# A change to a kernel

A Trainium2 kernel in raw Bass. Each change is traced through the code before it is run; then its result is given, and at the end why.

## The inputs

From the reference program:

~~~python
D_MODEL = 1024
BATCH = 1
SEQ = 512
DEPTH = 1
CHUNK = 64
NORM_EPS = 1e-6
N_HEADS_A = 4
HEAD_DIM_A = 128
KEY_DIM_A = N_HEADS_A * HEAD_DIM_A
VAL_DIM_A = N_HEADS_A * HEAD_DIM_A
CONV_WIDTH = 4
CONV_DIM = 2 * KEY_DIM_A + VAL_DIM_A
N_Q_HEADS_B = 8
N_KV_HEADS_B = 2
GQA_GROUP = N_Q_HEADS_B // N_KV_HEADS_B
HEAD_DIM_B = 64
Q_DIM_B = N_Q_HEADS_B * HEAD_DIM_B
KV_DIM_B = N_KV_HEADS_B * HEAD_DIM_B
WINDOW = 128
WINDOW_CHUNKS = WINDOW // CHUNK
IN_PROJ_WIDTHS = (CONV_DIM, VAL_DIM_A, N_HEADS_A, N_HEADS_A, Q_DIM_B, KV_DIM_B, KV_DIM_B, D_MODEL, D_MODEL)
IN_PROJ_DIM = sum(IN_PROJ_WIDTHS)
N_EXPERT_GROUPS = 4
EXPERTS_PER_GROUP = 4
N_EXPERTS = N_EXPERT_GROUPS * EXPERTS_PER_GROUP
TOP_K_IN_GROUP = 2
D_FF_EXPERT = 256
kernel_name = "hybrid_deltanet_swa_hmoe_block"
_drawn_inputs = setup_inputs
def setup_inputs(seed: int = 0) -> dict:
    key = jax.random.key(seed)
    ks = jax.random.split(key, 20)
    f32 = jnp.float32
    L = DEPTH
    def dense(k, shape, fan_in):
        return jax.random.normal(k, shape, f32) * fan_in ** -0.5
    def gain(k, shape):
        return 1.0 + 0.02 * jax.random.normal(k, shape, f32)
    dt = jnp.exp(jax.random.uniform(ks[5], (L, N_HEADS_A), f32, jnp.log(1e-3), jnp.log(1e-1)))
    return {
        "x": jax.random.normal(ks[0], (BATCH, SEQ, D_MODEL), f32),
        "norm_mix_w": gain(ks[1], (L, D_MODEL)),
        "w_in": dense(ks[2], (L, D_MODEL, IN_PROJ_DIM), D_MODEL),
        "conv_w": dense(ks[3], (L, CONV_WIDTH, CONV_DIM), CONV_WIDTH),
        "a_log": jnp.log(jax.random.uniform(ks[4], (L, N_HEADS_A), f32, 1.0, 16.0)),
        "dt_bias": dt + jnp.log(-jnp.expm1(-dt)),
        "delta_norm_w": gain(ks[6], (L, HEAD_DIM_A)),
        "sinks": 0.5 * jax.random.normal(ks[7], (L, N_Q_HEADS_B), f32),
        "w_out_a": dense(ks[8], (L, VAL_DIM_A, D_MODEL), VAL_DIM_A),
        "w_out_b": dense(ks[9], (L, Q_DIM_B, D_MODEL), Q_DIM_B),
        "w_out": dense(ks[10], (L, D_MODEL, D_MODEL), D_MODEL),
        "norm_ffn_w": gain(ks[11], (L, D_MODEL)),
        "w_router_group": dense(ks[12], (L, D_MODEL, N_EXPERT_GROUPS), D_MODEL),
        "b_router_group": 0.01 * jax.random.normal(ks[13], (L, N_EXPERT_GROUPS), f32),
        "w_router_expert": dense(ks[14], (L, D_MODEL, N_EXPERTS), D_MODEL),
        "b_router_expert": 0.01 * jax.random.normal(ks[15], (L, N_EXPERTS), f32),
        "w_gate": dense(ks[16], (L, N_EXPERTS, D_MODEL, D_FF_EXPERT), D_MODEL),
        "w_up": dense(ks[17], (L, N_EXPERTS, D_MODEL, D_FF_EXPERT), D_MODEL),
        "w_down": dense(ks[18], (L, N_EXPERTS, D_FF_EXPERT, D_MODEL), D_FF_EXPERT),
        "norm_final_w": gain(ks[19], (D_MODEL,)),
    }
def setup_inputs(seed=0):
    import zlib
    import numpy as np
    out = dict(_drawn_inputs(seed))
    spreads = {}
    factors = {'norm_mix_w': 2.678,
     'delta_norm_w': 12.297,
     'sinks': 64.0,
     'b_router_group': 54.081,
     'b_router_expert': 38.696,
     'norm_final_w': 8.067,
     'norm_ffn_w': 8.0}
    for name, (base, spread) in spreads.items():
        noise = np.random.default_rng([zlib.crc32(name.encode()), seed]).standard_normal(out[name].shape)
        drawn = base * np.exp(spread * noise) if base else spread * noise
        out[name] = __import__('jax').numpy.asarray(drawn.astype(out[name].dtype))
    for name, factor in factors.items():
        out[name] = (out[name] * factor).astype(out[name].dtype)
    return out
~~~

## The kernel

This version passes the check below. Parts that the changes do not touch are left out, as marked.

~~~python
from contextlib import ExitStack
import numpy as np
import concourse.bass as bass
from concourse import mybir
F32 = mybir.dt.float32
F32R = mybir.dt.float32r
ALU = mybir.AluOpType
ACT = mybir.ActivationFunctionType
AX = mybir.AxisListType
P = 128
D = 1024
S = 512
KT = D // P
TT = S // P
# ... lines 15 to 24 left out
NE = NG * EG
# ... lines 26 to 33 left out
C_GB = C_GA + D
U = 2048
RING = 2
# ... lines 37 to 41 left out
Z_ITEMS = KEYS_A // P
SIDE_ITEMS = 2 * (U_BRANCH - U_SIDE)
CONV_ITEMS = CONV // P
# ... lines 45 to 49 left out
KIND_G, KIND_U, KIND_D = 0, 1, 2
OVER = 2 * S // P - 1
UNITS = NE + OVER
SEQ = [0, 1, 2, 3]
# ... lines 54 to 57 left out
UH = U // 2
# ... lines 59 to 61 left out
def build(nc, a, out):
    ctx = ExitStack()
    cursor = [16512]
    def at(name, shape, dt, offset):
        return nc.alloc_sbuf_tensor_at(name, shape, dt, offset=offset)
# ... lines 67 to 72 left out
    with ctx:
        def sem(name):
            return ctx.enter_context(nc.semaphore(name))
        raw = [new(f"w_raw{i}", [P, U]) for i in range(RING)]
        whi = [new(f"w_hi{i}", [P, U], F32R) for i in range(RING)]
        wlo = [new(f"w_lo{i}", [P, U], F32R) for i in range(RING)]
        r_g = region(4 * 3 * 4 * S)
        r_h = region(4 * 2 * KT * S)
        h_hi = at("h_hi", [P, KT, S], F32R, r_h)
        h_lo = at("h_lo", [P, KT, S], F32R, r_h + 4 * KT * S)
        m_hi = at("merged_hi", [P, KT, S], F32R, r_h)
        m_lo = at("merged_lo", [P, KT, S], F32R, r_h + 4 * KT * S)
# ... lines 85 to 93 left out
        r_x = region(4 * TT * D)
        x = at("x_T", [P, TT, D], F32, r_x)
        gt = [at(f"gates_F{j}", [P, 4, S], F32, o) for j, o in enumerate((r_x, r_x + 8192, r_g + 16384, r_g))]
        r_o = region(4 * TT * D + 64)
        ob_hi = at("oB_hi", [P, 4, S], F32R, r_o)
        ob_lo = at("oB_lo", [P, 4, S], F32R, r_o + 4 * 4 * S)
        y = at("y_T", [P, TT, D], F32, r_x)
# ... lines 101 to 103 left out
        front = [at(f"row_sums{i}", [P, HA, P], F32, o) for i, o in enumerate((r_o + 8256, r_o + 10304, r_tmp, r_tmp + 2048))]
        dec_l = [at(f"decay_to_earlier{i}", [P, HA, P], F32, r_o + 12352 + 2048 * i) for i in range(2)]
        sq_kq = at("square_kq_T", [P, HA, P], F32, r_tmp + 12288)
        junk = at("square_junk", [P, D], F32, r_tmp)
        junk_f = at("square_junk_final", [P, D], F32, r_main)
# ... lines 109 to 123 left out
        pb = [at(f"probs{i}", [P, GRP, 2 * P], F32, o) for i, o in enumerate((r_x + 6144, r_tmp))]
# ... lines 125 to 140 left out
        eraw = [at(f"ew_raw{i}", [P, UH], F32, (r_g if i < 6 else r_b) + 4096 * (i % 6)) for i in range(EXPERT_RING)]
        gu_at = (r_main, ffn_raw)
        gu_hi = [at(f"gate_up_hi{i}", [P, 2, KT, FF], F32R, gu_at[i]) for i in range(2)]
        gu_lo = [at(f"gate_up_lo{i}", [P, 2, KT, FF], F32R, gu_at[i] + 16384) for i in range(2)]
        dn_hi = at("down_hi", [P, 2, D], F32R, ffn_raw + 32768)
        dn_lo = at("down_lo", [P, 2, D], F32R, ffn_raw + 40960)
        dn_hi_end = at("down_hi_last", [P, 2, D], F32R, gu_at[UNITS % 2])
        dn_lo_end = at("down_lo_last", [P, 2, D], F32R, gu_at[UNITS % 2] + 16384)
        tx = at("ffn_in_T", [P, TT, D], F32, r_h)
        hf = [at(f"residual_F{i}", [P, 4, S], F32, o) for i, o in enumerate((r_o, r_b + 8192))]
        junk_m = at("square_junk_ffn", [P, D], F32, ffn_raw + 8192)
        last_f = at("last_rows_F", [P, KT, P], F32, ffn_raw + 12288)
        xg = [at(f"unit_tokens{i}", [P, D], F32, r_h + 4096 * i) for i in range(2)]
        ot = [at(f"unit_out{i}", [P, D], F32, r_h + 8192 + 4096 * i) for i in range(2)]
        xs_hi = [at(f"unit_in_hi{i}", [P, KT, P], F32R, r_h + 16384 + 8192 * i) for i in range(2)]
        xs_lo = [at(f"unit_in_lo{i}", [P, KT, P], F32R, r_h + 20480 + 8192 * i) for i in range(2)]
        eg = at("gate_silu", [P, FF], F32, r_b + 8192)
        ea = [at(f"hidden_T{i}", [P, FF], F32, r_b + 9216 + 1024 * i) for i in range(2)]
        ea_hi = at("hidden_hi", [P, 2, P], F32R, r_tmp + 12288)
        ea_lo = at("hidden_lo", [P, 2, P], F32R, r_tmp + 13312)
        nfin = at("norm_final_b", [P, D], F32, r_tmp + 4096)
        nffn = at("norm_ffn_b", [P, D], F32, r_tmp + 8192)
        pair = [at(f"expert_rows{k}", [P, TT, D], F32, r_main + 16384 * k) for k in range(2)]
        out_t = at("out_T", [P, TT, D], F32, ffn_raw)
# ... lines 165 to 194 left out
        assert rt_at[0] <= r_o + 4 * TT * D + 64, rt_at[0] - r_o
# ... lines 196 to 202 left out
        invT = [at(f"inv_T{i}", [P, HA, P], F32, o) for i, o in enumerate((r_tmp + 12288, room))]
        mxs, nmx, esk, sms, den = ([at(f"{n_}{i}", [P, GRP], F32, room + 2048 + 64 * q + 32 * i) for i in range(2)]
                                   for q, n_ in enumerate(("score_max", "score_max_neg", "sink_term", "prob_sum", "prob_norm")))
        cols = new("small_cols", [P, 65])
        ssq = new("sum_squares", [P, TT])
        rst = new("rms_factor", [P, TT])
# ... lines 209 to 227 left out
        before = new("earlier_tokens", [P, P])
# ... lines 229 to 241 left out
        ridx = new("row_index", [P, UNITS + 1, 2], I32)
# ... lines 243 to 245 left out
        ps = [ctx.enter_context(nc.psum_tensor(f"bank{i}", [P, S], F32)) for i in range(8)]
        x_in = [sem(f"x_in{t}") for t in range(TT)]
        small_in = sem("small_in")
        raw_in = [sem(f"raw_in{i}") for i in range(RING)]
# ... lines 250 to 252 left out
        hi_done, lo_done = sem("w_hi_done"), sem("w_lo_done")
# ... lines 254 to 283 left out
        ffn_rooted = sem("ffn_root_inverted")
        rms_root, lg_ps = sem("ffn_rms_root"), sem("router_ps")
        rows_out = sem("ffn_rows_out")
# ... lines 287 to 289 left out
        ot_out = [sem(f"unit_rows_out{i}") for i in range(2)]
# ... lines 291 to 293 left out
        xt_ps, xs_hi_done, xs_lo_done = sem("unit_in_ps"), sem("unit_in_hi_done"), sem("unit_in_lo_done")
        gu_ps, gsilu, hid_done, hidt_ps = sem("gate_up_ps"), sem("gate_silu_done"), sem("hidden_done"), sem("hidden_F_ps")
        hid_hi, hid_lo, dn_ps, ot_done = sem("hidden_hi_done"), sem("hidden_lo_done"), sem("down_ps"), sem("unit_out_done")
        pair_in = [sem(f"expert_rows_in{t}") for t in range(TT)]
        tok_added = sem("y_added")
        pool_set = sem("gpsimd_set")
        IDENT_SET, CONSTS, DIST_SET, ROUTE_CONSTS, ZERO_SET, SUB_DONE = range(1, 7)
        choice_step = sem("choice_step")
        GD_IN, ED_IN, SEL_DONE, EXPERTS_KNOWN = range(1, 5)
# ... lines 303 to 308 stand in the diff
            if u < 6:
                c0 = P * CONV_ORDER[2 * u]
                return [(r, w_in[:, :, c0:c0 + 256])]
            if u < 8:
                q = w_in[:, :, C_QB:C_QB + HB * DB].rearrange("p k (g j c) -> p k j g c", g=KVB, j=GRP)
                return [(r[:, :, 128 * i + 64 * g:128 * i + 64 * g + 64], q[:, :, 2 * (u - 6) + i, g, :])
                        for i in range(2) for g in range(KVB)]
            if u < U_BRANCH:
# ... lines 317 to 319 left out
                elif v < 2:
# ... lines 321 to 329 left out
            return [(raw[u % RING][:, :].rearrange("p (k n) -> p k n", k=4),
# ... lines 331 to 333 left out
        def raw_value(u):
            return 16 * sum(unit_dmas(v) for v in range(u % RING, u + 1, RING))
# ... lines 336 to 348 left out
        def code_units(b):
            if b < EARLY:
                return ((0, 1), (1, 3), (4, 4), (8, 4), (12, 4))[b]
            return NE + 2 * (b - EARLY), min(2, UNITS - NE - 2 * (b - EARLY))
# ... lines 353 to 359 left out
        def out_count(n_, kh, t=TT - 1):
            return (TT + 1) * n_ + (t + 2 if kh else 1)
        def wait_used(eng, v):
            if v < U_SIDE:
                eng.wait_ge(proj_ps, 2 * (v + 1))
            elif v < U_BRANCH:
                eng.wait_ge(side_ps, 2 * (v - U_SIDE + 1))
            elif v < U_OUT:
# ... lines 368 to 371 left out
        for c in range(3 * UNITS):
            if c < 4:
                owner = c // 2
            elif c >= 3 * UNITS - 2:
                owner = c - 2 * UNITS
# ... lines 377 to 379 left out
                n = 2 * c + half
                LOADS.append((owner, n % EXPERT_RING))
        LOADS = [sum(1 for o, r in LOADS[:i + 1] if r == LOADS[i][1] and (SEQ[o] < NE) == (SEQ[LOADS[i][0]] < NE))
                 for i in range(len(LOADS))]
        def down_home(u):
# ... lines 385 to 390 stand in the diff
            if kind == KIND_G:
                c = 3 * u - 2 if u > 1 else 2 * u
            elif kind == KIND_U:
                c = 3 * u if u > 1 else 2 * u + 1
            else:
                c = 3 * u + 5 if u < UNITS - 2 else 3 * UNITS - (UNITS - u)
# ... lines 397 to 400 left out
        h_rows = nc.dram_tensor("ffn_rows", (S, D), F32)
        o_rows = nc.dram_tensor("expert_rows_hbm", (2 * S, D), F32)
# ... lines 403 to 407 left out
        kv_ = lambda r: r[:, :].rearrange("p (k n) -> p k n", k=KT)
# ... lines 409 to 421 left out
        def _(sp):
            for t in range(TT):
                sp.dma_start(x[:, t, :], a["x"][0, t * P:(t + 1) * P, :]).then_inc(x_in[t], 16)
            for u in range(UNITS_PRE):
                if u >= RING:
# ... lines 427 to 432 stand in the diff
                    for b in range(P // BLOCK):
                        bs = slice(BLOCK * b, BLOCK * (b + 1))
                        sp.dma_start(low_hbm[TT * HA * b:TT * HA * (b + 1), :].rearrange("c (i j) -> i c j", i=BLOCK),
                                     low[bs, :, :, bs].rearrange("p t h j -> p (t h) j")).then_inc(scratch_out, 16)
                    sp.wait_ge(scratch_out, 16 * (TT + P // BLOCK))
                    for half in range(2):
                        sp.dma_start(sub_l[64 * half:64 * half + 64, :, :].rearrange("p i j -> p (i j)"),
                                     low_hbm[:, :]).then_inc(low_in, 16)
                if u == U_SIDE + 3:
                    sp.wait_ge(pool_set, SUB_DONE)
                    for half in range(2):
                        for b in range(P // BLOCK):
                            c0 = BLOCK * b + HALF * half
                            p0 = 64 * half + TT * HA * b
                            sp.dma_start(inv_hbm[BLOCK * b:BLOCK * (b + 1), :, c0:c0 + HALF].rearrange("i c n -> c i n"),
                                         sub_x[p0:p0 + TT * HA, :, :]).then_inc(scratch_out, 16)
                    sp.wait_ge(scratch_out, 16 * (TT + 3 * (P // BLOCK)))
                    sp.wait_ge(front_done, TT)
                    sp.dma_start(inv[:, :, :, :].rearrange("p t h c -> p (t h) c"), inv_hbm[:, :, :]).then_inc(inv_in, 16)
                if u == U_SIDE + 4:
                    sp.dma_start(rw_raw[:, :, 0:NG], a["w_router_group"][0].rearrange("(k p) n -> p k n", k=KT)).then_inc(x2_in, 16)
                    sp.dma_start(rw_raw[:, :, NG:], a["w_router_expert"][0].rearrange("(k p) n -> p k n", k=KT)).then_inc(x2_in, 16)
                if u == 1:
                    sp.dma_start(ba_raw[:, :, :], w_in[:, :, C_BA:C_BA + 8]).then_inc(small_in, 16)
                    sp.dma_start(dtb[:, :], a["dt_bias"].to_broadcast([P, HA])).then_inc(small_in, 16)
                    sp.dma_start(alog[:, :], a["a_log"].to_broadcast([P, HA])).then_inc(small_in, 16)
                    sp.dma_start(sinkb[:, :], a["sinks"].to_broadcast([P, HB])).then_inc(small_in, 16)
                    sp.dma_start(brg[:, 0:NG], a["b_router_group"].to_broadcast([P, NG])).then_inc(small_in, 16)
                    sp.dma_start(brg[:, NG:], a["b_router_expert"].to_broadcast([P, NE])).then_inc(small_in, 16)
                    sp.wait_ge(pool_set, ZERO_SET)
                    for t in range(TT):
                        sp.dma_start(inv_hbm[:, HA * t:HA * (t + 1), :],
                                     sub_t[:, :, :].rearrange("p i c -> p (i c)").rearrange("p (h c) -> p h c", h=HA)).then_inc(scratch_out, 16)
            sp.wait_ge(mul_done, 16)
            sp.dma_start(y[:, :, :], a["x"][0].rearrange("(t p) d -> p t d", p=P)).then_inc(x2_in, 16)
            sp.dma_start(nfin[:, :], a["norm_final_w"].rearrange("(o d) -> o d", o=1).to_broadcast([P, D])).then_inc(x2_in, 16)
            sp.dma_start(nffn[:, :], a["norm_ffn_w"].to_broadcast([P, D])).then_inc(x2_in, 16)
            def load(kind, u):
                if SEQ[u] >= NE:
                    return
                for half in range(2):
                    slot, _, count = place(kind, u, half)
                    if count > EXPERT_RING:
                        sp.wait_ge(elo_done, count - EXPERT_RING)
                    src = (w_gate_v, w_up_v, w_down_v)[kind][SEQ[u]]
                    src = src[:, half, :] if kind == KIND_D else src[:, UH * half:UH * (half + 1)]
                    sp.dma_start(eraw[slot][:, :], src).then_inc(eraw_in[slot], 16)
            for u in range(2):
                load(KIND_G, u)
                load(KIND_U, u)
            for t in range(TT):
                if t < TT - 1:
                    sp.wait_ge(t_scaled, t + 1)
                else:
                    sp.wait_ge(choice_exp, ROW_SCALED)
                sp.dma_start(h_rows[t * P:(t + 1) * P, :], tx[:, t, :]).then_inc(rows_out, 16)
            for u in range(1, UNITS - 1):
                load(KIND_G, u + 1)
                load(KIND_D, u - 1)
                load(KIND_U, u + 1)
            load(KIND_D, UNITS - 2)
            load(KIND_D, UNITS - 1)
            sp.wait_ge(ot_out[(UNITS - 2) % 2], 16 * ((UNITS - 2) // 2 + 1))
            sp.wait_ge(ot_out[(UNITS - 1) % 2], 16 * ((UNITS - 1) // 2 + 1))
            sp.wait_ge(gu_ps, UNITS)
            for t in range(TT):
                for k in range(2):
                    sp.dma_start(pair[k][:, t, :], o_rows[S * k + t * P:S * k + (t + 1) * P, :]).then_inc(pair_in[t], 16)
            for t in range(TT):
                sp.wait_ge(fin_done, t + 1)
                sp.dma_start(out[0, t * P:(t + 1) * P, :], out_t[:, t, :]).then_inc(stored, 16)
            sp.wait_ge(stored, 16 * TT)
        @block.gpsimd
        def _(pool):
# ... lines 507 to 553 left out
            for j in range(BLOCK - 1):
# ... lines 555 to 557 left out
                ins = nc.gpsimd.tensor_tensor(sub_x[:, j + 1:, :], sub_x[:, j + 1:, :], sub_t[:, j + 1:, :], ALU.subtract)
# ... lines 559 to 562 left out
            def fetch(u):
# ... lines 564 to 567 left out
                nc.gpsimd.indirect_dma_start(
                    out=xg[u % 2][:, :], out_offset=None, in_=h_rows[:, :],
                    in_offset=bass.IndirectOffsetOnAxis(ap=ridx[:, c, 1:2], axis=0),
                    bounds_check=S - 1, oob_is_err=False).then_inc(xg_in[u % 2], 16)
            def load_extra(kind, u):
                if u >= UNITS or SEQ[u] < NE:
# ... lines 574 to 576 left out
                for half in range(2):
                    slot, _, count = place(kind, u, half)
                    pool.wait_ge(elo_done, count - EXPERT_RING)
                    c = 2 * (kind == KIND_D) + half
                    nc.gpsimd.indirect_dma_start(
                        out=eraw[slot][:, :], out_offset=None, in_=weight_rows[kind],
# ... lines 583 to 589 stand in the diff
                    bounds_check=2 * S - 1, oob_is_err=False).then_inc(ot_out[u % 2], 16)
            pool.wait_ge(rows_out, 16 * TT)
            for u in range(4):
                fetch(u)
            for u in range(UNITS):
                if u + 4 < UNITS:
# ... lines 596 to 601 left out
        def _(act):
# ... lines 603 to 607 left out
            def split_hi(u):
                act.wait_ge(raw_in[u % RING], raw_value(u))
                if u >= RING:
                    wait_used(act, u - RING)
                act.activation(whi[u % RING][:, :], raw[u % RING][:, :], ACT.Copy).then_inc(hi_done, 1)
            act.dma_start(rows[0:8, :], a["norm_mix_w"][0].rearrange("(k p) -> k p", p=P)).then_inc(rows_in, 16)
            act.dma_start(rows[8:56, :], a["conv_w"][0].rearrange("j (i p) -> (j i) p", p=P)).then_inc(rows_in, 16)
            act.dma_start(rows[56:57, :], a["delta_norm_w"]).then_inc(rows_in, 16)
            act.dma_start(rows[57:65, :], a["norm_ffn_w"][0].rearrange("(k p) -> k p", p=P)).then_inc(rows_in, 16)
            act.wait_ge(fills_set, 1)
            link(act.activation(warm[:, :], epsb[:, :], ACT.Sqrt))
            for t in range(TT):
# ... lines 620 to 629 stand in the diff
            act.wait_ge(small_in, 96)
            act.activation(ba_hi[:, :, :], ba_raw[:, :, :], ACT.Copy).then_inc(ba_hi_done, 1)
            split_hi(1)
            def conv_silu(i):
                act.wait_ge(conv_done, i + 1)
# ... lines 635 to 644 left out
            def decay_exps(t):
                act.wait_ge(dec_in, t + 1)
                act.activation(dec_l[t % 2][:, :, :], dec_l[t % 2][:, :, :], ACT.Exp, scale=-1.0).then_inc(dec_done, 1)
                act.activation(kq[:, t, :, :], kq[:, t, :, :], ACT.Exp).then_inc(dec_done, 1)
                act.activation(front[t][:, :, :], bank4(2 + t % 2), ACT.Exp).then_inc(dec_done, 1)
            for i in range(ITEMS):
                act.wait_ge(proj_ps, i + 1)
                if i < CONV_ITEMS:
# ... lines 653 to 655 left out
                    act.activation(xpad[i % 2][:, 3:3 + S], ps[i % 2][:, :], ACT.Copy).then_inc(proj_evac, 1)
                elif i < 16:
                    act.activation(qb[:, i - 12, :], ps[i % 2][:, :], ACT.Copy).then_inc(proj_evac, 1)
                elif i == 16:
                    act.activation(kb[:, :], ps[i % 2][:, :], ACT.Copy).then_inc(proj_evac, 1)
                else:
                    act.activation(v_f[:, :], ps[i % 2][:, :], ACT.Copy).then_inc(proj_evac, 1)
# ... lines 663 to 666 left out
                if i == 4:
# ... lines 668 to 671 left out
                    link(act.activation(ga3[:, :, :], ga2[:, :, :], ACT.Exp, scale=-1.0))
# ... lines 673 to 683 left out
            act.activation(vb[:, :, :], bank4(4), ACT.Copy).then_inc(vb_done, 1)
            def side_copy(f):
                act.wait_ge(side_ps, f + 1)
                if f < Z_ITEMS:
                    dst = fm[:, CONV_ITEMS + f, :]
                else:
                    dst = gt[(f - Z_ITEMS) // 4][:, (f - Z_ITEMS) % 4, :]
                act.activation(dst, side_bank(f)[:, :], ACT.Copy).then_inc(side_evac, 1)
# ... lines 692 to 700 left out
            for a_ in range(2 * TT):
                m, g = a_ // 2, a_ % 2
                if m:
# ... lines 704 to 706 left out
                    act.activation(pt[:, 0, :, :], bank4(2), ACT.Copy).then_inc(pt_prev, 1)
# ... lines 708 to 710 left out
                act.activation(pt[:, 1, :, :], bank4(3), ACT.Copy).then_inc(pt_cur, 1)
# ... lines 712 to 717 left out
                if g == 1:
                    act.wait_ge(obt_ps, m + 1)
                    act.activation(ob_hi[:, :, m * P:(m + 1) * P], bank4(5), ACT.Copy).then_inc(ob_hi_done, 1)
# ... lines 721 to 730 left out
            def inv_turned(n_):
                act.wait_ge(turn_ps, n_ + 1)
                act.activation(invT[n_ % 2][:, :, :], bank4(2), ACT.Copy).then_inc(turned, 1)
            def low_inv(c):
                act.wait_ge(lx_ps, c + 1)
                act.activation(d_x[:, :, :], bank4(2), ACT.Copy).then_inc(lx_done, 1)
            def gated_hi(m):
                act.wait_ge(oaf_done, m + 1)
                act.activation(oa_hi[:, :, m * P:(m + 1) * P], d_of[:, :, :], ACT.Copy).then_inc(oa_hi_done, 1)
# ... lines 740 to 744 left out
            for m in range(TT):
# ... lines 746 to 750 left out
                act.activation(d_vn[:, :, :], bank4(6), ACT.Copy).then_inc(vn_done, 1)
# ... lines 752 to 771 left out
            for j in range(4):
                act.activation(gt[j][:, :, :], gt[j][:, :, :], ACT.Sigmoid).then_inc(sg_done, 1)
                for r in range(2):
                    act.wait_ge(mul_done, 4 * j + 3 + r)
                    act.activation(m_hi[:, 2 * j + r, :], mrg[:, r, :], ACT.Copy).then_inc(mg_hi, 1)
# ... lines 777 to 779 left out
            def split_expert(kind, u):
                if kind == KIND_D:
                    if u == UNITS - 1:
                        act.wait_ge(gu_ps, u)
                    elif u:
                        act.wait_ge(dn_ps, u)
                    dst = [down_home(u)[0][:, h, :] for h in range(2)]
                else:
                    if u >= 2:
                        act.wait_ge(gu_ps, u - 1)
                    dst = halves(gu_hi[u % 2], kind)
                for half in range(2):
                    slot, arrived, _ = place(kind, u, half)
                    act.wait_ge(raw_sem(u, slot), arrived)
                    act.activation(dst[half], eraw[slot][:, :], ACT.Copy).then_inc(ehi_done, 1)
            for t in range(TT):
# ... lines 796 to 800 left out
                act.activation(hf[0][:, :, t * P:(t + 1) * P], bank4(4 + t % 3), ACT.Copy).then_inc(hf_act, 1)
            def last_features(half):
                for k in range(4):
                    ins = act.activation(last_f[:, 4 * half + k, :], hf[half][:, k, S - P:], ACT.Copy,
                                         scale=cols[:, 57 + 4 * half + k:58 + 4 * half + k])
                return ins
            act.wait_ge(lo_done, split_count(UNITS_PRE - 1))
            act.wait_ge(hf_act, TT)
            last_features(0)
            for t in range(TT):
# ... lines 811 to 813 left out
                act.activation(junk_m[:, :], y[:, t, :], ACT.Square, accum_out=ssq[:, t:t + 1]).then_inc(ssq2, 1)
                act.wait_ge(ssq2, t + 1)
                act.activation(rst[:, t:t + 1], ssq[:, t:t + 1], ACT.Sqrt, scale=1.0 / D, bias=epsb[:, :]).then_inc(rms_root, 1)
            act.wait_ge(hf_dve, TT)
            last_features(1).then_inc(hf_act, 1)
            act.wait_ge(ffn_rooted, TT)
            act.wait_ge(tt_ps, 2 * TT + 1)
            for h in range(2):
                ins = act.activation(tx[:, TT - 1, S * h:S * (h + 1)], ps[2 + h][:, :], ACT.Copy, scale=rst[:, TT - 1:TT])
            ins.then_inc(choice_exp, 1)
            act.wait_ge(choice_step, GD_IN)
            act.activation(gex[:, :, :], gex[:, :, :], ACT.Exp).then_inc(choice_exp, 1)
            act.wait_ge(choice_step, ED_IN)
            act.activation(dif[:, :], dif[:, :], ACT.Exp).then_inc(choice_exp, 1)
            split_expert(KIND_G, 1)
            split_expert(KIND_U, 1)
            def split_in_hi(u):
                act.wait_ge(xt_ps, u + 1)
                if u >= 2:
                    act.wait_ge(gu_ps, u - 1)
                for h in range(2):
                    act.activation(xs_hi[u % 2][:, 4 * h:4 * h + 4, :], bank4(turn_bank_of(u, h)), ACT.Copy).then_inc(xs_hi_done, 1)
            def unit_out(u):
# ... lines 837 to 844 stand in the diff
                if u:
                    act.wait_ge(gu_ps, u)
                    if u >= 2:
                        act.wait_ge(hid_done, u - 1)
# ... lines 849 to 855 stand in the diff
                if u:
                    if u < UNITS:
                        split_expert(KIND_D, u - 1)
                    act.wait_ge(hidt_ps, u)
                    act.activation(ea_hi[:, :, :], hid_bank(u - 1), ACT.Copy).then_inc(hid_hi, 1)
                if u == UNITS - 1:
# ... lines 862 to 867 stand in the diff
                act.wait_ge(tok_added, t + 1)
                if t:
                    act.wait_ge(ssq2, TT + t)
                act.activation(junk[:, :], y[:, t, :], ACT.Square, accum_out=ssq[:, t:t + 1]).then_inc(ssq2, 1)
                act.wait_ge(ssq2, TT + t + 1)
                act.activation(rst[:, t:t + 1], ssq[:, t:t + 1], ACT.Sqrt, scale=1.0 / D, bias=epsb[:, :]).then_inc(rms_root, 1)
        @block.vector
        def _(dve):
# ... lines 876 to 880 left out
            def split_lo(u):
                s = u % RING
                dve.wait_ge(hi_done, split_count(u))
                dve.tensor_tensor(wlo[s][:, :], raw[s][:, :], whi[s][:, :].bitcast(F32), ALU.subtract).then_inc(lo_done, 1)
            dve.memset(epsb[:, :], EPS).then_inc(fills_set, 1)
            for i in range(EG):
                dve.memset(prio[:, i:i + 1], float(EG - i))
            for t in range(TT):
                if t == 2:
                    dve.wait_ge(rows_ps, 1)
                    dve.tensor_copy(cols[:, :], ps[7][:, 0:65]).then_inc(cols_done, 1)
# ... lines 892 to 902 stand in the diff
            dve.wait_ge(hi_done, split_count(0))
            dve.tensor_tensor(kv_(wlo[0])[:, :, P:], kv_(raw[0])[:, :, P:], kv_(whi[0])[:, :, P:].bitcast(F32),
                              ALU.subtract).then_inc(lo_done, 1)
            for i in range(2):
                dve.memset(xpad[i][:, 0:3], 0.0).then_inc(fills_set, 1)
            dve.wait_ge(ba_hi_done, 1)
            dve.tensor_tensor(ba_lo[:, :, :], ba_raw[:, :, :], ba_hi[:, :, :].bitcast(F32), ALU.subtract).then_inc(ba_lo_done, 1)
# ... lines 910 to 937 left out
            def decay_args(t):
                dve.wait_ge(row_ps, t + 1)
                for h in range(HA):
                    dve.scalar_tensor_tensor(dec_l[t % 2][:, h, :], bank4(2 + t % 2)[:, h, :], gT[:, t, h:h + 1], late[:, :],
                                             ALU.subtract, ALU.add)
                for h in range(HA):
                    ins = dve.scalar_tensor_tensor(kq[:, t, h, :], bank4(2 + t % 2)[:, h, :], gT[:, t, h:h + 1], negm[:, :],
                                                   ALU.subtract, ALU.add)
# ... lines 946 to 959 left out
            for i in range(ITEMS):
# ... lines 961 to 967 left out
                if i == 6:
# ... lines 969 to 971 left out
                    dve.tensor_tensor(gsum[:, 1, :], gsum[:, 2, :], gsum[:, 0, :], ALU.subtract).then_inc(gsum_sub, 1)
# ... lines 973 to 1024 left out
            def score_max(a_):
# ... lines 1026 to 1039 left out
                dve.tensor_tensor(esk[v][:, :], sinkb[:, heads], mxs[v][:, :], ALU.subtract).then_inc(max_done, 1)
            def out_lo(m):
                dve.wait_ge(ob_hi_done, m + 1)
                ts = slice(m * P, (m + 1) * P)
                dve.tensor_tensor(ob_lo[:, :, ts], bank4(5), ob_hi[:, :, ts].bitcast(F32), ALU.subtract).then_inc(ob_lo_done, 1)
# ... lines 1045 to 1084 left out
            def gated_lo(m):
                dve.wait_ge(oa_hi_done, m + 1)
                ts = slice(m * P, (m + 1) * P)
                dve.tensor_tensor(oa_lo[:, :, ts], d_of[:, :, :], oa_hi[:, :, ts].bitcast(F32), ALU.subtract).then_inc(oa_lo_done, 1)
# ... lines 1089 to 1134 left out
            for j in range(4):
# ... lines 1136 to 1148 left out
                for r in range(2):
                    dve.wait_ge(mg_hi, 2 * j + r + 1)
                    dve.tensor_tensor(m_lo[:, 2 * j + r, :], mrg[:, r, :], m_hi[:, 2 * j + r, :].bitcast(F32),
                                      ALU.subtract).then_inc(mg_lo, 1)
                split_lo(U_BRANCH + 2 + j)
            split_lo(UNITS_PRE - 2)
            def split_expert_lo(kind, u):
                for half in range(2):
                    slot, _, count = place(kind, u, half)
                    dve.wait_ge(ehi_done, count)
                    if kind == KIND_D:
                        dst, hi = down_home(u)[1][:, half, :], down_home(u)[0][:, half, :]
                    else:
                        dst, hi = halves(gu_lo[u % 2], kind)[half], halves(gu_hi[u % 2], kind)[half]
                    dve.tensor_tensor(dst, eraw[slot][:, :], hi.bitcast(F32), ALU.subtract).then_inc(elo_done, 1)
# ... lines 1164 to 1178 left out
                dve.wait_ge(out_used, out_count(n_, 1, t))
                o = y[:, t, 512 * n_:512 * (n_ + 1)]
                dve.tensor_tensor(o, o, ps[4 * (1 - n_) + t][:, :], ALU.add).then_inc(y_done, 1)
            def ffn_root(t):
                dve.wait_ge(rms_root, t + 1)
                dve.reciprocal(rst[:, t:t + 1], rst[:, t:t + 1]).then_inc(ffn_rooted, 1)
                dve.wait_ge(ffn_rooted, t + 1)
            def ffn_norm(t):
                dve.scalar_tensor_tensor(tx[:, t, :], y[:, t, :], rst[:, t:t + 1], nffn[:, :],
                                         ALU.mult, ALU.mult).then_inc(t_scaled, 1)
            def residual_features(t):
                dve.wait_ge(tt_ps, TT + t + 1)
                dve.tensor_copy(hf[1][:, :, t * P:(t + 1) * P], bank4(4 + (TT + t) % 3)).then_inc(hf_dve, 1)
            for t in range(TT):
                residual(0, t)
            split_lo(UNITS_PRE - 1)
            split_expert_lo(KIND_G, 0)
            split_expert_lo(KIND_U, 0)
            residual(1, 0)
            for t in range(1, TT):
                residual(1, t)
                residual_features(t - 1)
# ... lines 1201 to 1209 stand in the diff
                link(dve.tensor_tensor(key, key, bc_mid(prio[:, :], TT), ALU.mult))
                link(dve.tensor_reduce(kmx[:, :], key, AX.X, ALU.max))
                link(dve.tensor_tensor(oh, key, bc_last(kmx[:, :], EG), ALU.is_equal))
            def over_experts(ap):
                return ap.unsqueeze(3).broadcast_to([P, TT, NG, EG])
# ... lines 1215 to 1217 left out
            for t in range(TT):
                ins = dve.scalar_tensor_tensor(lg[:, t, :], ps[7][:, (NG + NE) * t:(NG + NE) * (t + 1)], rst[:, t:t + 1],
# ... lines 1220 to 1223 left out
            dve.tensor_tensor(gex[:, :, :], gl, bc_last(gmx[:, :], NG), ALU.subtract).then_inc(choice_step, 1)
# ... lines 1225 to 1232 left out
            dve.tensor_tensor(dif[:, :], m2[:, :], m1[:, :], ALU.subtract).then_inc(choice_step, 1)
# ... lines 1234 to 1258 left out
            def row_ids(b):
                u0, n_u = code_units(b)
                dve.wait_ge(ids_ps, b + 1)
                codes = code_bank(b)[:, 3 * u0:3 * (u0 + n_u)].rearrange("p (u c) -> p u c", c=3)
                link(dve.tensor_scalar(idf[:, 0:n_u, :], codes[:, :, 0:2], -float(P), EMPTY, ALU.mult, ALU.add))
                dve.tensor_tensor(ridx[:, u0:u0 + n_u, :], idf[:, 0:n_u, :], codes[:, :, 2:3].broadcast_to([P, n_u, 2]),
# ... lines 1265 to 1272 stand in the diff
            row_ids(2)
            one_hots(4)
            row_ids(3)
            dve.wait_ge(choice_exp, GD_OUT)
            link(dve.tensor_reduce(gsm[:, :], gex[:, :, :], AX.X, ALU.add))
# ... lines 1278 to 1283 left out
            row_ids(4)
            split_expert_lo(KIND_G, 1)
            def split_in_lo(u):
                for h in range(2):
                    dve.wait_ge(xs_hi_done, 2 * u + h + 1)
                    ins = dve.tensor_tensor(xs_lo[u % 2][:, 4 * h:4 * h + 4, :], bank4(turn_bank_of(u, h)),
                                            xs_hi[u % 2][:, 4 * h:4 * h + 4, :].bitcast(F32), ALU.subtract)
                ins.then_inc(xs_lo_done, 1)
            def extra_units():
# ... lines 1293 to 1301 left out
                link(dve.tensor_tensor(obase[:, :], ends[:, :], ovn[:, :], ALU.subtract))
# ... lines 1303 to 1309 left out
                link(dve.tensor_tensor(zf[:, :, :], bc_mid(dpos[:, :], OVER), bc_last(slot_c[:, :], 2 * TT), ALU.subtract))
# ... lines 1311 to 1315 left out
            for u in range(UNITS + 1):
# ... lines 1317 to 1321 left out
                if 0 < u < UNITS - 1:
                    split_expert_lo(KIND_G, u + 1)
                if u + 1 < UNITS:
# ... lines 1325 to 1327 left out
                if u:
                    if u < UNITS:
                        split_expert_lo(KIND_D, u - 1)
                    dve.wait_ge(hid_hi, u)
                    dve.tensor_tensor(ea_lo[:, :, :], hid_bank(u - 1), ea_hi[:, :, :].bitcast(F32),
                                      ALU.subtract).then_inc(hid_lo, 1)
                if u == UNITS - 1:
                    split_expert_lo(KIND_D, u)
                if 0 < u < UNITS - 1:
                    split_expert_lo(KIND_U, u + 1)
                if 1 <= u <= 4:
                    row_ids(EARLY + u - 1)
                    if u < 4:
                        one_hots(EARLY + u)
            def add_experts(t):
                dve.wait_ge(pair_in[t], 32)
# ... lines 1344 to 1349 stand in the diff
                dve.scalar_tensor_tensor(out_t[:, t, :], y[:, t, :], rst[:, t:t + 1], nfin[:, :],
                                         ALU.mult, ALU.mult).then_inc(fin_done, 1)
            add_experts(0)
            for t in range(1, TT):
                add_experts(t)
# ... lines 1355 to 1357 left out
        def _(pe):
            def three(out_ap, lhs_hi, lhs_lo, rhs_hi, rhs_lo, first, last):
                pe.matmul(out_ap, lhs_hi, rhs_hi, start=first, stop=False)
                pe.matmul(out_ap, lhs_hi, rhs_lo, start=False, stop=False)
                return pe.matmul(out_ap, lhs_lo, rhs_hi, start=False, stop=last)
# ... lines 1363 to 1406 left out
                ins.then_inc(kq_ps if q else kk_ps, 1)
            for i in range(ITEMS):
                u, half = i // 2, i % 2
                hi = whi[u % RING][:, :].rearrange("p (k n) -> p k n", k=KT)
                lo = wlo[u % RING][:, :].rearrange("p (k n) -> p k n", k=KT)
# ... lines 1412 to 1424 stand in the diff
                        g_all = gdt[:, :, :].rearrange("p t h -> p (t h)")
                        pe.matmul(ps[5][:, 0:16], tri[:, :], g_all, start=True, stop=True)
                        pe.matmul(ps[5][:, 16:32], ones[:, :], g_all, start=True, stop=True).then_inc(gsum_ps, 1)
                    wh, wl = (w[:, k, 128 * half:128 * half + 128] for w in (hi, lo))
                    ins = three(bank[:, :], wh, wl, h_hi[:, k, :], h_lo[:, k, :], k == 0, k == KT - 1)
# ... lines 1430 to 1460 left out
            def side(steps):
                for _ in range(steps):
# ... lines 1463 to 1465 left out
                    hi, lo = kv_(whi[u % RING]), kv_(wlo[u % RING])
                    cs = slice(P * (f % 2), P * (f % 2 + 1))
                    if k == 0:
                        pe.wait_ge(lo_done, split_count(u))
                        if f >= 2:
                            pe.wait_ge(side_evac, f - 1)
                    ins = three(side_bank(f)[:, :], hi[:, k, cs], lo[:, k, cs], h_hi[:, k, :], h_lo[:, k, :],
# ... lines 1473 to 1565 left out
            for m in range(TT):
# ... lines 1567 to 1586 left out
                src = d_r if m else d_v[0]
                for h in range(HA):
                    ins = pe.matmul(bank4(6)[:, h, :], invT[m % 2][:, h, :], src[:, h, :], start=True, stop=True)
# ... lines 1590 to 1624 left out
            for j in range(4):
                u = U_BRANCH + j
                hi, lo = kv_(whi[u % RING]), kv_(wlo[u % RING])
                pe.wait_ge(lo_done, split_count(u))
                for r in range(4):
# ... lines 1630 to 1637 left out
                    for k in range(4):
                        kk = k + (4 if r < 2 else 0)
                        ins = three(branch_bank(j, r)[:, :], hi[:, kk, cs], lo[:, kk, cs], xh[:, k, :], xl[:, k, :],
                                    k == 0, k == 3)
                    ins.then_inc(mg_ps, 1)
            def residual_turn(half, t):
# ... lines 1644 to 1647 left out
                elif q >= 3:
# ... lines 1649 to 1665 left out
            for n_ in range(2):
                for kh in range(2):
                    u = U_OUT + 2 * n_ + kh
                    hi, lo = (w[u % RING][:, :].rearrange("p (k n) -> p k n", k=4) for w in (whi, wlo))
                    pe.wait_ge(lo_done, split_count(u))
# ... lines 1671 to 1673 left out
                    for t in range(TT):
                        ts = slice(t * P, (t + 1) * P)
                        for k in range(4):
                            kk = 4 * kh + k
                            ins = three(ps[4 * (1 - n_) + t][:, :], m_hi[:, kk, ts], m_lo[:, kk, ts], hi[:, k, :], lo[:, k, :],
# ... lines 1679 to 1727 left out
            def unit_in(u):
# ... lines 1729 to 1731 left out
                elif u:
                    pe.wait_ge(xs_lo_done, u)
# ... lines 1734 to 1737 left out
            def gate_up(u, ks):
                b = u % 2
                for k in ks:
                    ins = three(ps[b][:, :], xs_hi[b][:, k, :], xs_lo[b][:, k, :], gu_hi[b][:, :, k, :], gu_lo[b][:, :, k, :],
# ... lines 1742 to 1744 left out
            def hidden_f(u):
                pe.wait_ge(hid_done, u + 1)
                for f in range(2):
                    ins = pe.transpose(hid_bank(u)[:, f, :], ea[u % 2][:, P * f:P * (f + 1)], ident[:, :])
                ins.then_inc(hidt_ps, 1)
# ... lines 1750 to 1762 stand in the diff
            for u in range(UNITS):
                if u + 1 < UNITS:
                    unit_in(u + 1)
                if 1 <= u <= 4:
                    row_codes(EARLY + u - 1)
                pe.wait_ge(elo_done, place(KIND_U, u)[2])
                pe.wait_ge(xs_lo_done, u + 1)
# ... lines 1770 to 1777 left out
            hidden_f(UNITS - 1)
            down(UNITS - 1)
# ... lines 1780 to 1782 left out
def kernel(**inputs):
# ... lines 1784 to 1791 left out
    out = nc.dram_tensor("out_y", (1, S, D), F32, kind="ExternalOutput").ap()
# ... lines 1793 to 1795 left out
~~~

## The check

Each version is built for the chip and then run in the instruction-level simulator with its race detector on. The run must end, and the outputs must be finite and agree with the reference within bounds. A version can fail by a data race, a semaphore race, a deadlock, NaN or inf, wrong values, a read of memory that it has not written, or a refusal by the build. The simulator fills memory that was never written with NaN and refuses most reads of bytes that still belong to an earlier tile. The race detector takes semaphore waits and drains, with what follows from them, as order. Queue order serves between TensorE's matmuls and transposes, except in the row-tile case below; on another engine it does not order a compute instruction's write after an earlier compute instruction's read, whatever the distance. It also counts as data races, when nothing orders them, two engines on one PSUM bank and 32-partition quadrant, reads included; two matmuls from different row tiles of one tiling mode into one bank and quadrant; and two Pool instructions in which different Q7 cores both read or both write the same 16 partitions, the cores being counted from each operand's start partition. A wait on an engine's compute instruction covers its earlier compute instructions. Most reads of SBUF or PSUM bytes last written under another tensor's name are refused, padding included.

## Change 1, to the kernel above

~~~diff
--- before.py
+++ after.py
@@ -303,6 +303,7 @@
         choice_exp = sem("choice_exp")
         ROW_SCALED, GD_OUT, ED_OUT = range(1, 4)
         fin_done, stored = sem("final_done"), sem("stored")
+        first_in, first_hi, first_lo = sem("w_first_rows_in"), sem("w_first_rows_hi"), sem("w_first_rows_lo")
         w_in = a["w_in"][0].rearrange("(k p) n -> p k n", p=P)
         def unit_sources(u):
             r = raw[u % RING][:, :].rearrange("p (k n) -> p k n", k=KT)
@@ -385,6 +386,8 @@
             return (dn_hi_end, dn_lo_end) if u == UNITS - 1 else (dn_hi, dn_lo)
         def turn_bank_of(u, h):
             return (5, 4)[h] if u == 1 else 2 + h
+        def down_banks(u):
+            return (2, 3) if u == UNITS - 1 else (5, 6)
         def raw_sem(u, slot):
             return eraw_in[slot] if SEQ[u] < NE else extra_in[slot // 2]
         def place(kind, u, half=1):
@@ -427,6 +430,9 @@
                     sp.wait_ge(hi_done, split_count(u - RING))
                     sp.wait_ge(lo_done, split_count(u - RING))
                 for dst, src in unit_sources(u):
+                    if u == 0:
+                        sp.dma_start(dst[:, 0:KT // 2, :], src[:, 0:KT // 2, :]).then_inc(first_in, 16)
+                        dst, src = dst[:, KT // 2:, :], src[:, KT // 2:, :]
                     sp.dma_start(dst, src).then_inc(raw_in[u % RING], 16)
                 if u == U_SIDE - 1:
                     sp.wait_ge(low_done, TT)
@@ -583,7 +589,7 @@
                         in_offset=bass.IndirectOffsetOnAxis(ap=wix[:, x_, c:c + 1], axis=0),
                         bounds_check=2 * P * NE - 1, oob_is_err=False).then_inc(extra_in[slot // 2], 16)
             def spread(u):
-                pool.wait_ge(ot_done, u + 1)
+                pool.wait_ge(ot_done, u + 2 if u == UNITS - 1 else u + 1)
                 nc.gpsimd.indirect_dma_start(
                     out=o_rows[:, :], out_offset=bass.IndirectOffsetOnAxis(ap=ridx[:, SEQ[u], 0:1], axis=0),
                     in_=ot[u % 2][:, :], in_offset=None,
@@ -620,10 +626,13 @@
                 act.wait_ge(x_in[t], 16)
                 link(act.activation(junk[:, :], x[:, t, :], ACT.Square, accum_out=ssq[:, t:t + 1]))
                 act.activation(rst[:, t:t + 1], ssq[:, t:t + 1], ACT.Sqrt, scale=1.0 / D, bias=epsb[:, :]).then_inc(ssq_done, 1)
-            act.wait_ge(raw_in[0], raw_value(0))
-            act.activation(kv_(whi[0])[:, :, 0:P], kv_(raw[0])[:, :, 0:P], ACT.Copy).then_inc(hi_done, 1)
+            act.wait_ge(first_in, 16)
+            act.activation(kv_(whi[0])[:, 0:KT // 2, 0:P], kv_(raw[0])[:, 0:KT // 2, 0:P], ACT.Copy).then_inc(first_hi, 1)
             act.wait_ge(cols_done, 1)
             for k in range(KT):
+                if k == KT // 2:
+                    act.wait_ge(raw_in[0], raw_value(0))
+                    act.activation(kv_(whi[0])[:, KT // 2:, 0:P], kv_(raw[0])[:, KT // 2:, 0:P], ACT.Copy).then_inc(hi_done, 1)
                 act.wait_ge(ht_ps, k + 1)
                 act.activation(h_hi[:, k, :], ps[k][:, :], ACT.Copy, scale=cols[:, k:k + 1]).then_inc(ht_hi, 1)
             act.activation(kv_(whi[0])[:, :, P:], kv_(raw[0])[:, :, P:], ACT.Copy).then_inc(hi_done, 1)
@@ -837,8 +846,8 @@
                 act.wait_ge(dn_ps, u + 1)
                 if u >= 2:
                     act.wait_ge(ot_out[u % 2], 16 * (u // 2))
-                for h in range(2):
-                    ins = act.activation(ot[u % 2][:, S * h:S * (h + 1)], ps[5 + h][:, :], ACT.Copy)
+                for h in range(1 if u == UNITS - 1 else 2):
+                    ins = act.activation(ot[u % 2][:, S * h:S * (h + 1)], ps[down_banks(u)[h]][:, :], ACT.Copy)
                 ins.then_inc(ot_done, 1)
             split_in_hi(0)
             for u in range(UNITS + 1):
@@ -849,7 +858,7 @@
                     act.activation(eg[:, :], ps[(u - 1) % 2][:, 0:FF], ACT.Silu).then_inc(gsilu, 1)
                 if 0 < u < UNITS - 1:
                     split_expert(KIND_G, u + 1)
-                if u >= 2:
+                if 2 <= u < UNITS:
                     unit_out(u - 2)
                 if u + 1 < UNITS:
                     split_in_hi(u + 1)
@@ -862,6 +871,7 @@
                     split_expert(KIND_D, u)
                 if 0 < u < UNITS - 1:
                     split_expert(KIND_U, u + 1)
+            unit_out(UNITS - 2)
             unit_out(UNITS - 1)
             act.activation(warm[:, :], epsb[:, :], ACT.Sqrt)
             for t in range(TT):
@@ -892,11 +902,15 @@
                 dve.wait_ge(ssq_done, t + 1)
                 link(dve.reciprocal(rst[:, t:t + 1], rst[:, t:t + 1]))
                 dve.tensor_scalar(x[:, t, :], x[:, t, :], rst[:, t:t + 1], None, ALU.mult).then_inc(x_scaled, 1)
-            dve.wait_ge(hi_done, 1)
-            dve.tensor_tensor(kv_(wlo[0])[:, :, 0:P], kv_(raw[0])[:, :, 0:P], kv_(whi[0])[:, :, 0:P].bitcast(F32),
-                              ALU.subtract).then_inc(lo_done, 1)
+            dve.wait_ge(first_hi, 1)
+            dve.tensor_tensor(kv_(wlo[0])[:, 0:KT // 2, 0:P], kv_(raw[0])[:, 0:KT // 2, 0:P],
+                              kv_(whi[0])[:, 0:KT // 2, 0:P].bitcast(F32), ALU.subtract).then_inc(first_lo, 1)
             dve.wait_ge(cols_done, 1)
             for k in range(KT):
+                if k == KT // 2:
+                    dve.wait_ge(hi_done, 1)
+                    dve.tensor_tensor(kv_(wlo[0])[:, KT // 2:, 0:P], kv_(raw[0])[:, KT // 2:, 0:P],
+                                      kv_(whi[0])[:, KT // 2:, 0:P].bitcast(F32), ALU.subtract).then_inc(lo_done, 1)
                 dve.wait_ge(ht_hi, k + 1)
                 dve.scalar_tensor_tensor(h_lo[:, k, :], ps[k][:, :], cols[:, k:k + 1],
                                          h_hi[:, k, :].bitcast(F32), ALU.mult, ALU.subtract).then_inc(ht_lo, 1)
@@ -1201,9 +1215,10 @@
                 if t < TT - 1:
                     ffn_root(t - 1)
                     ffn_norm(t - 1)
+                if t == TT - 2:
+                    ffn_root(t)
+                    ffn_norm(t)
             residual_features(TT - 1)
-            ffn_root(TT - 2)
-            ffn_norm(TT - 2)
             ffn_root(TT - 1)
             def one_hot(oh, v, vmax, key):
                 link(dve.tensor_tensor(key, v, bc_last(vmax, EG), ALU.is_equal))
@@ -1265,8 +1280,8 @@
                                   ALU.add).then_inc(ids_done, 1)
                 dve.wait_ge(ids_done, b + 1)
             one_hots(0)
+            row_ids(0)
             one_hots(1)
-            row_ids(0)
             one_hots(2)
             row_ids(1)
             one_hots(3)
@@ -1344,6 +1359,11 @@
                 link(dve.scalar_tensor_tensor(y[:, t, :], pair[0][:, t, :], w1[:, t:t + 1], y[:, t, :], ALU.mult, ALU.add))
                 dve.scalar_tensor_tensor(y[:, t, :], pair[1][:, t, :], w2[:, t:t + 1], y[:, t, :],
                                          ALU.mult, ALU.add).then_inc(tok_added, 1)
+            def unit_out_half(u):
+                dve.wait_ge(dn_ps, u + 1)
+                dve.wait_ge(ot_out[u % 2], 16 * (u // 2))
+                dve.tensor_copy(ot[u % 2][:, S:], ps[down_banks(u)[1]][:, :]).then_inc(ot_done, 1)
+            unit_out_half(UNITS - 1)
             def final_norm(t):
                 dve.wait_ge(rms_root, TT + t + 1)
                 link(dve.reciprocal(rst[:, t:t + 1], rst[:, t:t + 1]))
@@ -1412,13 +1432,15 @@
                 if i:
                     pe.wait_ge(lo_done, split_count(u))
                 else:
-                    pe.wait_ge(lo_done, 1)
+                    pe.wait_ge(first_lo, 1)
                     pe.wait_ge(pool_set, CONSTS)
                 if i >= 2:
                     pe.wait_ge(proj_evac, i - 1)
                 bank = ps[i % 2]
                 for k in range(KT):
                     if i == 0:
+                        if k == KT // 2:
+                            pe.wait_ge(lo_done, 1)
                         pe.wait_ge(ht_lo, k + 1)
                     if i == 6 and k == 2:
                         pe.wait_ge(gates_done, 2)
@@ -1750,13 +1772,15 @@
             def down(u):
                 pe.wait_ge(elo_done, place(KIND_D, u)[2])
                 pe.wait_ge(hid_lo, u + 1)
-                if u:
+                if u == UNITS - 1:
+                    pe.wait_ge(xs_lo_done, UNITS)
+                elif u:
                     pe.wait_ge(ot_done, u)
                 w_hi, w_lo = down_home(u)
                 for n_ in range(2):
                     ns = slice(S * n_, S * (n_ + 1))
                     for f in range(2):
-                        ins = three(ps[5 + n_][:, :], ea_hi[:, f, :], ea_lo[:, f, :], w_hi[:, f, ns], w_lo[:, f, ns],
+                        ins = three(ps[down_banks(u)[n_]][:, :], ea_hi[:, f, :], ea_lo[:, f, :], w_hi[:, f, ns], w_lo[:, f, ns],
                                     f == 0, f == 1)
                 ins.then_inc(dn_ps, 1)
             unit_in(0)
~~~

### Trace

1. Hunks in order.
- New semaphores `first_in`, `first_hi`, `first_lo`.
- `down_banks(u)`: PSUM banks 2, 3 for the last unit, otherwise 5, 6.
- SP: the unit 0 load is cut into k 0..3 (`first_in`) and k 4..7 (`raw_in[0]`).
- Pool `spread`: the last unit waits for `ot_done` u + 2.
- ACT front: `whi[0]` columns 0:128 are split in two k halves (`first_hi`, `hi_done`).
- ACT `unit_out`: the last unit copies only half 0, from the new bank.
- ACT loop: `unit_out(UNITS - 2)` moves from trip u = UNITS to after the loop.
- DVE front: `wlo[0]` is split in two (`first_lo`, `lo_done`).
- DVE: `ffn_root(2)` and `ffn_norm(2)` move into trip t = 2.
- DVE: `row_ids(0)` comes before `one_hots(1)`.
- DVE: new `unit_out_half`, which increments `ot_done`.
- PE: item 0 waits on `first_lo`, then `lo_done`. `down` gets a new wait and new banks for the last unit.

2. Front loads. `unit_sources(0)` gives one pair, so `first_in` reaches 16 for k 0..3 and `raw_in[0]` gets 16 for k 4..7. ACT waits `first_in` 16 before the first half. It waits `raw_value(0)` at k = 4 before the second. The later copy of `[:, :, P:]` follows both waits, so it reads landed bytes only. For reload of `raw[0]` at u = 2, SP waits on `hi_done` and `lo_done` at `split_count(0)`. Those waits cover the earlier `first_hi` and `first_lo` instructions on the same engines. This closes.

3. Can the front deadlock? ACT issues the second `whi` half at k = 4, before `h_hi` k = 4, and after only `ht_ps` 4. DVE at k = 4 has consumed `ht_hi` 4 and waits `hi_done` 1, which that copy supplies. PE item 0 waits `first_lo` 1, then `ht_lo` 1..4, then `lo_done` 1 at k = 4. DVE issues that `lo_done` before `ht_lo` 5, with no need for a PE result from item 0. The chain is acyclic. The counts stay 1, then 2, for unit 0, so `split_count` is undisturbed.

4. Front operands: `kv_(whi[0])[:, 0:KT // 2, 0:P]` is a [128, 4, 128] view in SBUF. PE reads k 0..3 after `first_lo`, whose DVE instruction waited `first_hi`. It reads k 4..7 after `lo_done` 1, which waited `hi_done` 1. Every byte is written before its read.

5. `ffn_norm(2)` early. `tx` starts at `r_h` with 4096 bytes per t, and `m_hi` starts there with 2048 bytes per k. So `tx[:, 2, :]` lies on `m_hi` k = 4 and 5. Does PE still read those for kh = 1, t = 3? `residual(1, 2)` waits only `out_count(1, 1, 2)` = 5 + 4 = 9, while t = 3 is count 10. `residual_features(1)` waits `tt_ps` 6, and if `residual_turn(1, 1)` is issued after the t = 3 matmuls, that wait covers them. That placement is among the lines left out, so this stays undecided. `tx[:, 0:2]` overlays k 0..3, which only kh = 0 reads, so those two do not raise the question.

6. `ffn_root` counts: roots now run 0, 1, 2, 3 as before, so the waits `ffn_rooted >= t + 1` match. `rms_root` 3 needs row 2 of y, and both its halves are added by `residual(1, 2)`. The rest of ACT's waits there (811 to 813) are left out.

7. `row_ids(0)` before `one_hots(1)`: it waits `ids_ps` 1. Whether PE's codes of block 0 need only `one_hots(0)` stands in lines left out. The visible pattern `row_ids(EARLY + u - 1)` before `one_hots(EARLY + u)` later on uses the same order, but it does not decide block 0.

8. Last unit's PSUM. OVER = 2·512/128 − 1 = 7, so UNITS = 23. `turn_bank_of(22, h)` gives banks 2, 3, and `down(22)` now writes those. It waits `xs_lo_done` 23. That DVE instruction follows `xs_hi_done` 46, so both readers of the turned unit are finished. `unit_out(21)` reads banks 5, 6 while `down(22)` writes 2, 3: no conflict. ACT then reads bank 2 and DVE bank 3, also distinct.

9. ACT's moved `unit_out(21)`. Trip u = 22 runs `unit_out(20)`, giving `ot_done` 21, which `down(21)` awaits. Trip 23 runs the hidden split for unit 22 (`hid_hi` 23), then `unit_out(21)` and `unit_out(22)` follow. `down(22)` no longer waits for `ot_done` 22, so it needs no progress by ACT beyond `hid_hi` 23. No cycle results, but PE is released from `unit_out(21)`.

10. `ot_done` now has two incrementing engines. ACT supplies 23 (units 0..22) and DVE one more, 24 in total. `spread(22)` waits 24, which only all of them meet. `spread(21)` waits `u + 1` = 22. Can DVE's increment be among those 22? DVE runs:
- `dve.wait_ge(dn_ps, 23)`, met by `down(22)`;
- `dve.wait_ge(ot_out[0], 176)`, met by spreads 0, 2, …, 20, which is 11 × 16.
Neither includes `unit_out(21)` or `spread(21)`, the latter being on `ot_out[1]`.

11. Is there a path through another wait? `down(22)` needs `elo_done` for D of unit 22, `hid_lo` 23 and `xs_lo_done` 23. `hid_lo` 23 comes from DVE after `hid_hi` 23, and ACT issues `hid_hi` 23 before `unit_out(21)`. `spread(20)` needs `ot_done` 21, that is `unit_out(20)`. So every ancestor of the DVE copy lies ahead of `unit_out(21)` on ACT.
A legal schedule has ACT slow on `unit_out(21)`: `ot_done` is 21, DVE finishes its half of unit 22 and makes it 22. `spread(21)` then starts while `ot[1]` is still being written. The wait for 22 can be met by either increment, and the DVE increment is unordered with it. In likely timing ACT wins, since 12 matmuls stand between `hid_lo` and `dn_ps` 23, but timing is not order.

12. Tail: DVE's copy is fp32 PSUM to SBUF, legal. It writes `ot[0][:, S:]` after `spread(20)` has landed, so that write-after-read is ordered. `add_experts` follows through `pair_in`, after SP's wait on both `ot_out` sums: [0] at 16·12 and [1] at 16·11. SP therefore waits for both last spreads.

13. Weighing. The shared `ot_done` ambiguity at `spread(21)` follows from printed lines and exists whatever the schedule. The `tx` over `m_hi` question would be an earlier data race, but it depends on unseen PE order. The front split and bank change close. The forecast is a semaphore race on `ot_done`, with the values likely right in the simulated timing.

Verdict before the run: it fails with a semaphore race (chance of passing: 9 in 100).

### Result

The version failed with a data race.

~~~text
RaceCondition: Single-core race (core 0)
WRITE(ffn_in_T_136) without proper synchronization with prior op READ(merged_hi_57) which is PE instruction #1813, but this WRITE is only synchronized with PE instructions through #1807.
Prior Instruction I-6073 :  PE Matmult out=[dt.float32@bank3_set:[[512, 128], [1, 512]]] in=[dt.float32r@w_lo0_53_set:[[2048, 128], [1, 512]], dt.float32r@merged_hi_57_set+2432:[[4096, 128], [1, 128]]] start_tensor_calc=False stop_tensor_calc=False tile_size=(128, 128) tile_position=(0, 0) 
Current Instruction I-3317 : DVE TensorScalarPtr wait:S[ffn_root_inverted]>=3 out=[dt.float32@ffn_in_T_136_set+2048:[[4096, 128], [1, 1024]]] in=[dt.float32@y_T_72_set+2048:[[4096, 128], [1, 1024]], dt.float32@rms_factor_219_set+2:[[4, 128], [1, 1]], dt.float32@norm_ffn_b_155_set:[[1024, 128], [1, 1024]]] op0=AluOpType.mult reverse0=False op1=AluOpType.mult reverse1=False apply_transpose=False is_tensor_scalar_addr=False is_scalar_tensor_tensor=True is_tensor_tensor_scan=False negate_second_output=False  update:S[ffn_scaled]++1
~~~

## Trying a fix

The message sets DVE's write of `tx[:, 2, :]`, elements 2048 to 3071, against a PE read at `merged_hi` + 2432 = 4·512 + 384: k = 4, t = 3, into bank 3, so `n_` = 1, `kh` = 1. PE is covered through #1807; the read is #1813. The moved `ffn_norm(t)` set this off: formerly `residual(1, 3)` waited `out_count(1, 1, 3)` = 10 first, now only 9 for t = 2 precedes it. The repair can order this write after PE's t = 3 group; a wait for 10, likely that group's end, keeps the early norm. Step 10's `ot_done` slip is mended too: DVE's increment could stand in for `unit_out(21)` at `spread(21)`, so `unit_out_half` first waits for 22.

~~~diff
--- before.py
+++ after.py
@@ -1218,4 +1218,5 @@
                 if t == TT - 2:
                     ffn_root(t)
+                    dve.wait_ge(out_used, out_count(1, 1))
                     ffn_norm(t)
             residual_features(TT - 1)
@@ -1362,4 +1363,5 @@
             def unit_out_half(u):
                 dve.wait_ge(dn_ps, u + 1)
+                dve.wait_ge(ot_done, u)
                 dve.wait_ge(ot_out[u % 2], 16 * (u // 2))
                 dve.tensor_copy(ot[u % 2][:, S:], ps[down_banks(u)[1]][:, :]).then_inc(ot_done, 1)
~~~

`residual(1, 3)`, next on DVE, already waits for 10, so the earlier wait adds no cycle unless PE's last group needs `ffn_norm(2)`, which the old order excluded. ACT's `unit_out(21)` needs nothing from DVE's half copy, so the wait for 22 closes as well; DVE's increment then follows all 22 that `spread(21)` counts, and `spread(22)` still gets 24. The remaining risk is `row_ids(0)` before `one_hots(1)`, whose PE side is left out. Chance of passing: 85 in 100.

The patched version passed the check.

The pass confirms that the write of `tx[:, 2, :]` now follows the t = 3 matmuls, and the wait for 10 cures that fault while `ffn_norm(2)` stays ahead of `residual(1, 3)`. The line that increments `out_used` is left out; that a count of 10 covers the t = 3 group is read from `residual(1, 3)`, which reads bank 3 behind a wait for the same count. The `ot_done` wait closes step 11's schedule, but no run tested it alone. It also holds DVE's copy behind `unit_out(21)`, an overlap that a separate semaphore would keep. The patched version was not run on a chip.

## Why change 1 failed

The rule is the check's: a write on one engine must be ordered after another engine's earlier read of the same bytes, by semaphore waits or drains and what follows from them. Before the change that order came from `residual(1, TT - 1)`, which stood ahead of `ffn_norm(TT - 2)` on DVE. A chip is exposed too: the Trainium skill's architecture page calls unsynchronised access by independent engines a real hazard, and an early DVE write could replace operands still to be read.

The trace in hindsight. Step 5 reached the right place with the right numbers, but let a conjecture that `residual_turn(1, 1)` might follow the t = 3 matmuls hold the question open, and step 13 ranked it below the later fault, so its forecast of a semaphore race named the wrong fault for this run. Of the printed waits, only `dve.wait_ge(out_used, out_count(n_, 1, t))` at t = 3 names those matmuls, and the move took `ffn_norm(2)` out from behind it. The place also comes far earlier in the run than `spread(21)`, so it deserved first rank.

Steps 10 and 11 are sound as read, but the failing run stopped before that place, so no run showed their fault.

To carry over. When an instruction moves ahead of a semaphore wait, recount what that wait covered for every tensor sharing the bytes that the instruction reads or writes. If only a possible unseen wait could replace it, rank the place as a likely race.
